# A change to a kernel

A Trainium2 kernel in raw Bass for eight cores. Each change is traced through the code before it is run; then its result is given, and at the end why.

## The inputs

From the reference program:

~~~python
D_MODEL = 2048
BATCH = 16
SEQ = 256
DEPTH = 1
DEC_BATCH = 4
DEC_SEQ = 2048
PAST_LEN = 256
GRID_W = 64
ATT_HEAD_DIM = 64
V_HEAD_DIM = 2 * ATT_HEAD_DIM
ATT_WIDTH = D_MODEL // 2
N_ATT_HEADS = ATT_WIDTH // V_HEAD_DIM
QK_WIDTH = N_ATT_HEADS * 2 * ATT_HEAD_DIM
SGU_WIDTH = D_MODEL // 2
SGU_GROUP_DIM = 128
N_SGU_GROUPS = SGU_WIDTH // SGU_GROUP_DIM
CHUNK = 128
MIX_WIDTH = ATT_WIDTH + SGU_WIDTH
IN_WIDTH = 2 * QK_WIDTH + ATT_WIDTH + 2 * SGU_WIDTH
D_FF = 4 * D_MODEL
Q_BLOCK = 128
ROPE_BASE = 10000.0
EPS = 1e-6
kernel_name = "hybrid_diffattn_sgu_dit_step"
def setup_inputs(seed: int = 0) -> dict:
    key = jax.random.key(seed)
    ks = jax.random.split(key, 24)
    f32 = jnp.float32
    nrm = lambda k, s, sc: jax.random.normal(k, s, f32) * sc
    L, D = DEPTH, D_MODEL
    return {
        "x_prompt": nrm(ks[0], (BATCH, SEQ, D), 1.0),
        "x_sample": nrm(ks[1], (DEC_BATCH, DEC_SEQ, D), 1.0),
        "cache_k": nrm(ks[2], (DEC_BATCH, L, PAST_LEN, N_ATT_HEADS, 2, ATT_HEAD_DIM), 1.0),
        "cache_v": nrm(ks[3], (DEC_BATCH, L, PAST_LEN, N_ATT_HEADS, V_HEAD_DIM), 1.0),
        "c": nrm(ks[4], (DEC_BATCH, D), 1.0),
        "c_ctx": nrm(ks[5], (D,), 1.0),
        "w_ada": nrm(ks[6], (L, D, 6 * D), 0.5 * D ** -0.5),
        "b_ada": nrm(ks[7], (L, 6 * D), 0.02),
        "norm1_w": 1.0 + nrm(ks[8], (L, D), 0.02),
        "norm2_w": 1.0 + nrm(ks[9], (L, D), 0.02),
        "w_in": nrm(ks[10], (L, D, IN_WIDTH), D ** -0.5),
        "q_norm_w": 1.0 + nrm(ks[11], (L, ATT_HEAD_DIM), 0.02),
        "k_norm_w": 1.0 + nrm(ks[12], (L, ATT_HEAD_DIM), 0.02),
        "lambda_q1": nrm(ks[13], (L, ATT_HEAD_DIM), 0.1),
        "lambda_k1": nrm(ks[14], (L, ATT_HEAD_DIM), 0.1),
        "lambda_q2": nrm(ks[15], (L, ATT_HEAD_DIM), 0.1),
        "lambda_k2": nrm(ks[16], (L, ATT_HEAD_DIM), 0.1),
        "subln_w": 1.0 + nrm(ks[17], (L, V_HEAD_DIM), 0.02),
        "sgu_norm_w": 1.0 + nrm(ks[18], (L, SGU_WIDTH), 0.02),
        "w_s": nrm(ks[19], (L, N_SGU_GROUPS, CHUNK, CHUNK), CHUNK ** -0.5),
        "b_s": 1.0 + nrm(ks[20], (L, N_SGU_GROUPS, CHUNK), 0.01),
        "w_o": nrm(ks[21], (L, MIX_WIDTH, D), MIX_WIDTH ** -0.5),
        "w_ff1": nrm(ks[22], (L, D, D_FF), D ** -0.5),
        "w_ff2": nrm(ks[23], (L, D_FF, D), D_FF ** -0.5),
    }
~~~

## The kernel

This version passes the check below. Parts that the changes do not touch are left out, as marked.

~~~python
import heapq
import math
from collections import deque
import numpy as np
import concourse.bass as bass
import concourse.mybir as mybir
from concourse.bass_utils import run_bass_kernel_spmd
F32 = mybir.dt.float32
BF16 = mybir.dt.bfloat16
AF = mybir.ActivationFunctionType
ALU = mybir.AluOpType
AX = mybir.AxisListType
D = 2048
# ... lines 14 to 17 left out
K = 1024
SB = 16512
# ... lines 20 to 26 left out
ADA_SLACK = 2000.0
# ... lines 28 to 46 left out
class Pool:
    def __init__(self, S, items=()):
        self.S = S
        self.free = deque(items)
        self.want = []
        self.held = set()
    def give(self, x):
        for r in self.want:
            if r[0] == "fix" and x in r[2]:
                r[2].discard(x)
                if not r[2]:
                    self.want.remove(r)
                    self.S.wake(r[3], None)
                return
        self.free.append(x)
        self.serve()
    def serve(self):
        while self.free:
            best = None
            for r in self.want:
                if r[0] == "any" and (best is None or r[1] < best[1]):
                    best = r
            if best is None:
                return
            self.want.remove(best)
            self.S.wake(best[3], self.free.popleft())
    def ask(self, th):
        self.S.seq += 1
        self.want.append(("any", (th.prio, self.S.seq), None, th))
        self.serve()
    def ask_fixed(self, th, items):
        missing = set(items)
        for x in items:
            if x in self.free:
                self.free.remove(x)
                missing.discard(x)
        if not missing:
            self.S.wake(th, None)
        else:
            self.want.append(("fix", 0, missing, th))
class Thread:
    __slots__ = ("gen", "prio", "end")
class Sched:
    def __init__(self, nc):
# ... lines 91 to 101 left out
        self.bank = [dict() for _ in range(8)]
# ... lines 103 to 113 left out
        self.mode = None
# ... lines 115 to 119 left out
    def sbuf(self, name, shape, dt, off):
        h = self.nc.alloc_sbuf_tensor_at(name, list(shape), dt, offset=off)
        a = h[:]
        size = 2 if dt == BF16 else 4
        row = int(np.prod(shape[1:]))
        assert off % 32 == 0 and off + row * size <= SBEND, (name, off)
        self.tens[a.tensor.name] = ("s", off, row, size)
        return a
# ... lines 128 to 131 left out
    def banks_of(self, ap):
        size = 2 if ap.dtype == BF16 else 4
        row = 16384 // size
        lo = ap.offset % row
        hi = lo + sum(st * (n - 1) for st, n in ap.ap[1:])
        return range(lo * size // 2048, hi * size // 2048 + 1)
    def grans(self, ap):
        key = (ap.tensor.name, ap.offset, ap.ap)
        g = self.cache.get(key)
        if g is None:
            kind, off, row, size = self.tens[ap.tensor.name]
# ... lines 143 to 153 left out
            lo = (off + offs * size) // 4
            hi = (off + (offs + inner) * size + 3) // 4
# ... lines 156 to 160 left out
    def add(self, eng, fn, reads=(), writes=(), key=None, dr=(), dw=()):
        dma = key is not None
        deps = set()
        sr, sw, banks = [], [], set()
        for a in reads:
            if self.tens[a.tensor.name][0] == "p":
                banks.update(self.banks_of(a))
            else:
                sr.append(self.grans(a))
        for a in writes:
            if self.tens[a.tensor.name][0] == "p":
                banks.update(self.banks_of(a))
            else:
                sw.append(self.grans(a))
        raw = set()
        for g in sr:
            raw.update(np.unique(self.lw[g]).tolist())
        for g in sw:
            raw.update(np.unique(self.lw[g]).tolist())
            for e in ENGS:
                if e != "pe" or eng != "pe" or dma:
                    deps.update(np.unique(self.lr[e][g]).tolist())
# ... lines 183 to 192 stand in the diff
            for e, n in self.bank[b].items():
                if e != eng:
                    deps.add(n)
        for k in dr:
            st = self.dram.get(k)
            if st:
                raw.add(st[0])
        for k in dw:
            st = self.dram.get(k)
            if st:
                deps.add(st[0])
                deps.update(st[1])
        if dma and key in self.dlast:
            deps.add(self.dlast[key])
        deps.discard(0)
        raw.discard(0)
        need = []
        for i in deps | raw:
# ... lines 211 to 260 left out
        for g in sw:
# ... lines 262 to 264 left out
        for b in banks:
            self.bank[b][eng] = i
        for k in dr:
            self.dram.setdefault(k, [0, []])[1].append(i)
        for k in dw:
# ... lines 270 to 274 left out
    def post(self, eng, cost, emit, lat, mode=None, nbytes=0, prio=None):
# ... lines 276 to 284 left out
        _, _, ev, cost, emit, lat, mode, nbytes = heapq.heappop(self.q[eng])
# ... lines 286 to 312 left out
    def dma_plan(self):
# ... lines 314 to 318 left out
        left = min(self.rings[k][0][0] / v for k, v in sh.items())
# ... lines 320 to 327 left out
        self.at(max(left, 0.0), tick)
    def wake(self, th, val):
        self.at(0, lambda: self.step(th, val))
    def spawn(self, gen, prio):
        th = Thread()
        th.gen, th.prio, th.end = gen, prio, Ev()
        self.live += 1
        self.wake(th, None)
        return th.end
    def step(self, th, val):
        while True:
# ... lines 339 to 362 left out
            left = [e for e in y if not e.done]
# ... lines 364 to 383 left out
    def mm(self, ops, mode="full", cost=None, prio=None):
# ... lines 385 to 411 left out
    def act(self, out, in_, func, bias=0.0, scale=1.0, accum=None):
        rd = [in_] + [x for x in (bias, scale) if not isinstance(x, float)]
# ... lines 414 to 417 left out
    def acts(self, ops, cost, table=()):
        def emit():
            if table:
                self.nc.scalar.preload_act_table_set(table[0])
            for out, in_, func, bias, scale in ops:
                rd = [in_] + [x for x in (bias, scale) if not isinstance(x, float)]
                self.add("act", lambda e: e.activation(out=out, in_=in_, func=func, bias=bias, scale=scale), reads=rd, writes=[out])
# ... lines 425 to 429 left out
    def tt(self, out, a, b, op, eng="dve"):
        if eng == "any":
            eng = self.pick({"dve": self.cdve((out, a, b), count(a), two=True), "pool": 150 + 2.5 * count(a)})
        cost = self.cdve((out, a, b), count(a), two=True) if eng == "dve" else 150 + 2.5 * count(a)
        return self.post(eng, cost, lambda: self.add(eng, lambda e: e.tensor_tensor(out=out, in0=a, in1=b, op=op),
                                                     reads=[a, b], writes=[out]), LAT[eng])
    def ts(self, out, a, s1, s2, op0, op1=ALU.bypass):
        rd = [a] + [x for x in (s1, s2) if x is not None and not isinstance(x, float)]
        kw = {} if s2 is None else {"op1": op1}
        return self.post("dve", self.cdve((out, a), count(a), scal=len(rd) - 1), lambda: self.add(
            "dve", lambda e: e.tensor_scalar(out=out, in0=a, scalar1=s1, scalar2=s2, op0=op0, **kw), reads=rd, writes=[out]), LAT["dve"])
    def affine(self, out, a, scale, bias):
        n = count(a)
        e = self.pick({"act": self.cact(n, 2 if bias is not None and scale is not None else 1), "dve": self.cdve((out, a), n, scal=2)})
        if scale is None:
            if e == "act":
                return self.act(out, a, AF.Identity, bias=bias)
            return self.ts(out, a, bias, None, ALU.add)
# ... lines 448 to 451 left out
        if bias is None:
            return self.ts(out, a, scale, None, ALU.mult)
        return self.ts(out, a, scale, bias, ALU.mult, ALU.add)
    def stt(self, out, a, s, b, op0, op1, accum=None):
        rd = [a, b] + ([s] if not isinstance(s, float) else [])
        kw = {} if accum is None else {"accum_out": accum}
        return self.post("dve", (140 + count(a)) / 0.96 + (85 if accum is not None else 0), lambda: self.add(
            "dve", lambda e: e.scalar_tensor_tensor(out=out, in0=a, scalar=s, in1=b, op0=op0, op1=op1, **kw),
            reads=rd, writes=[out] + ([accum] if accum is not None else [])), LAT["dve"])
    def copy(self, out, a, eng="any"):
        if eng == "any":
            eng = self.pick({"act": self.cact(count(a)), "dve": self.cdve((out, a), count(a))})
        if eng == "act":
            return self.act(out, a, AF.Copy)
        return self.post("dve", self.cdve((out, a), count(a)), lambda: self.add(
            "dve", lambda e: e.tensor_copy(out=out, in_=a), reads=[a], writes=[out]), LAT["dve"])
    def red(self, out, a):
        return self.post("dve", (140 + count(a)) / 0.96, lambda: self.add(
            "dve", lambda e: e.tensor_reduce(out=out, in_=a, axis=AX.X, op=ALU.add), reads=[a], writes=[out]), LAT["dve"])
    def recip(self, out, a):
        return self.post("dve", 200.0, lambda: self.add("dve", lambda e: e.reciprocal(out=out, in_=a), reads=[a], writes=[out]), LAT["dve"])
    def memset(self, a, v):
        return self.post("dve", (70 + count(a)) / 0.96, lambda: self.add("dve", lambda e: e.memset(a, v), writes=[a]), LAT["dve"])
    def load(self, out, src, key, cast=False, dr=(), prio=None, parts=1):
        if parts > 1:
            n = out.shape[1] // parts
            left = [parts]
            ev = Ev()
            def one():
                left[0] -= 1
                if not left[0]:
                    ev.fire()
            for i in range(parts):
                self.load(out[:, i * n:(i + 1) * n], src[:, i * n:(i + 1) * n], "%s_%d" % (key, i), cast, dr, prio).then(one)
            return ev
        eng = "pool" if cast else "sp"
        nb = 128 * count(src) * 4 if src.ap[0][1] == 128 else 4 * int(np.prod([n for _, n in src.ap]))
        return self.post(eng, 600.0 if cast else 450.0, lambda: self.add(
            eng, lambda e: e.dma_start(out=out, in_=src), writes=[out], key=key, dr=dr), 0, nbytes=nb, prio=prio)
    def store(self, dst, in_, key, dw=(), prio=None, rows=128):
        nb = rows * count(in_) * (2 if in_.dtype == BF16 else 4)
        return self.post("sp", 450.0, lambda: self.add(
            "sp", lambda e: e.dma_start(out=dst, in_=in_), reads=[in_], key=key, dw=dw), 0, nbytes=nb, prio=prio)
    def turn(self, out, in_, key, sbuf_src=True, dr=(), prio=None):
        n = count(out)
        return self.post("sp", 300.0 + 1.7 * n, lambda: self.add(
            "sp", lambda e: e.dma_start_transpose(out=out, in_=in_), reads=[in_] if sbuf_src else [], writes=[out], key=key, dr=dr),
# ... lines 499 to 505 left out
    return int(np.prod([n for _, n in ap.ap[1:]]))
def bview(ap, dims):
    return bass.AP(ap.tensor, ap.offset, [list(ap.ap[0])] + [list(d) for d in dims])
def flat(ap):
    n = len(ap.shape)
    if n == 2:
        return ap
    names = "abcd"[:n - 1]
    return ap.rearrange("p %s -> p (%s)" % (" ".join(names), " ".join(names)))
def build_program():
    nc = bass.Bass("TRN2", target_bir_lowering=False)
    def din(name, shape):
        return nc.dram_tensor(name, list(shape), F32, kind="ExternalInput").ap()
    def dout(name, shape):
        return nc.dram_tensor(name, list(shape), F32, kind="ExternalOutput").ap()
# ... lines 521 to 523 left out
    wa0 = din("wa0", [8, 128, 8192]); wa1 = din("wa1", [32, 128, 4096])
    bcol = din("bcol", [128, 4, 16, 2]); brow = din("brow", [16, 16, 32])
# ... lines 526 to 535 left out
    gsc = nc.dram_tensor("gsc", [2, 2, D], F32).ap()
    gpart = nc.dram_tensor("gpart", [2, 8, 4, 2, 256], F32).ap()
    attd = nc.dram_tensor("attd", [12, 128, 8, 128], BF16).ap()
    x1d = nc.dram_tensor("x1d", [12, 128, D], F32).ap()
    def xrows(tt):
        return xp[tt * 128:(tt + 1) * 128, :] if tt < 4 else xs[(tt - 4) * 128:(tt - 3) * 128, :]
    def yrows(tt):
        return yp[tt * 128:(tt + 1) * 128, :] if tt < 4 else ys[(tt - 4) * 128:(tt - 3) * 128, :]
    S = Sched(nc)
    PS = S.psum("ps")
    PSB = PS.bitcast(BF16)
    banks = Pool(S, range(8))
    def bank(j):
        return PS[:, j * 512:(j + 1) * 512]
    def bank16(j):
        return PSB[:, j * 1024:(j + 1) * 1024]
    o = [0]
    def const(name, shape, dt=F32):
        size = int(np.prod(shape[1:])) * (2 if dt == BF16 else 4)
        a = S.sbuf(name, shape, dt, SB + o[0])
        o[0] += (size + 31) // 32 * 32
        return a
    identb = const("identb", [128, 128], BF16)
    scT = const("scT", [128, 16, 32], BF16)
    A1 = const("A1", [128, 16, 2]); S1 = const("S1", [128, 16, 2])
    A2 = const("A2", [128, 16, 2]); S2 = const("S2", [128, 16, 2])
    nw_t = const("nw_t", [128, 2, 16, 2]); bcol_t = const("bcol_t", [128, 4, 16, 2])
    sel_t = const("sel_t", [128, 2]); subw = const("subw", [128, 128]); sgw = const("sgw", [128, 8])
    qkw_t = const("qkw_t", [128, 4, 64])
# ... lines 565 to 576 stand in the diff
    def hts(kc, tt, n=1):
        if tt < 12:
            return hT[:, kc, tt * 128:(tt + n) * 128]
        return hO[:, kc, (tt - 12) * 128:(tt - 12 + n) * 128]
    wring = [S.sbuf("wr%d" % i, [128, 16, 256], BF16, SB + (94 + 8 * i) * K) for i in range(3)]
    SLOT = 28864
    b0 = SB + 118 * K
    KT, QT, VV = [], [], []
    for i in range(2):
        b = b0 + i * SLOT
        KT.append(S.sbuf("KT%d" % i, [128, 22, 2, 128], BF16, b))
        QT.append(S.sbuf("QT%d" % i, [128, 12, 2, 128], BF16, b + 11264))
        VV.append(S.sbuf("VV%d" % i, [128, 22, 2, 130], BF16, b + 11264 + 6144))
    slot1 = b0 + SLOT
    z1 = b0 + 2 * SLOT
    p1 = z1 + 16 * K
    sqs = Pool(S, [S.sbuf("sq%d" % i, [128, 512], F32, z1 + i * 2048) for i in range(2)])
    t1s = Pool(S, [S.sbuf("t1", [128, 512], F32, z1 + 4096)])
    t2s = Pool(S, [S.sbuf("t2", [128, 512], F32, z1 + 6144)])
    kr = [S.sbuf("kr%d" % i, [128, 512], BF16, z1 + 8192 + i * 1024) for i in range(8)]
    krs = Pool(S, range(8))
    Pt = [S.sbuf("P%d" % i, [128, 2, 1024], BF16, p1 + i * 4096) for i in range(3)]
    Ps = Pool(S)
    modl = S.sbuf("modl", [128, 256], F32, p1 + 12 * K)
    ots = Pool(S, [S.sbuf("ot%d" % i, [128, 256], F32, p1 + (13 + i) * K) for i in range(2)])
    on = [S.sbuf("on%d" % i, [128, 256], BF16, p1 + 15 * K + i * 512) for i in range(4)]
    ons = Pool(S, range(4))
    ada = [S.sbuf("ada%d" % i, [128, 16, 512], BF16, b) for i, b in enumerate((SB + 62 * K, SB + 78 * K, b0))]
    adas = Pool(S, range(3))
    xt = [S.sbuf("xt%d" % i, [128, D], F32, b) for i, b in enumerate((p1, p1 + 8 * K, slot1))]
    xts = Pool(S, range(3))
    xn = [S.sbuf("xn%d" % i, [128, D], BF16, slot1 + (8 + 4 * i) * K) for i in range(5)]
    xns = Pool(S, range(5))
# ... lines 610 to 616 left out
    def evs(n):
        return [Ev() for _ in range(n)]
    def link(op, ev):
        op.then(ev.fire)
        return op
# ... lines 622 to 624 left out
    ada_ev, xev, xnev, raw_ev = [evs(4) for _ in range(8)], evs(20), evs(20), evs(EARLY)
    mod_ev, h_ev = evs(4), evs(4)
# ... lines 627 to 630 left out
    def loads0():
        def ada_load(u):
            j = yield adas
            adabuf[u] = j
            for i in range(4):
                c = slice(i * 2048, (i + 1) * 2048)
                link(S.load(flat(ada[j])[:, c], wa0[u][:, c], "big%d_%d" % (j, i), cast=True), ada_ev[u][i])
        def w_load(i):
            link(S.load(flat(wring[i]), wqkv[i], "wr%d" % i, cast=True, parts=4), W0["qkv"[i]])
        yield from ada_load(0)
        link(S.load(identb, ident, "ident", cast=True), ident_ev)
        yield from ada_load(1)
        w_load(0)
        yield from ada_load(2)
        w_load(1)
        for u in range(3, 8):
            yield from ada_load(u)
# ... lines 648 to 651 left out
    def loads1():
        yield link(S.load(cT_t, cT, "cT"), Ev())
        S.memset(epsc, EPS)
        a = S.memset(scT, 0.0)
        yield S.act(cE_t, cT_t, AF.Exp, scale=-1.0)
        yield S.act(cE_t, cE_t, AF.Ln, bias=1.0)
        yield [a, S.act(cE_t, cE_t, AF.Exp, scale=-1.0)]
        yield link(S.tt(scT[:, :, 0:2], cT_t, cE_t, ALU.mult), sc_ev)
    def x_loads():
        def one(tt):
# ... lines 662 to 664 left out
            link(S.load(xt[j], xrows(tt), "x%s%d" % ("q" if q else "", j), cast=q), xev[tt])
        for tt in range(2):
            yield from one(tt)
        yield [S.load(bcol_t, bcol, "bcol"), S.load(nw_t, nwc, "nwc"), S.load(sel_t, selsum, "sel")]
        const_ev.fire()
        for tt in range(2, EARLY):
            yield from one(tt)
        ops = [S.load(qkw_t, qkw, "qkw"), S.load(lam_t, lamv, "lamv"), S.load(subw, sublnw, "subw"), S.load(sgw, sgunw, "sgw"),
               S.load(tab_c, rcos, "rcos"), S.load(tab_s, rsin, "rsin")]
        S.spawn(tables(ops), 28)
        yield adabuf_ev
        for tt in range(EARLY, 20):
            yield from one(tt)
    def tables(ops):
        yield ops
        done = []
        for (dst, src, n, w) in ((cosq, tab_c, 8, 0), (cosk, tab_c, 16, 2), (sinq, tab_s, 8, 1), (sink, tab_s, 16, 3)):
            done.append(S.tt(dst, src[:, 0:n, :], qkw_t[:, w:w + 1, :].to_broadcast([128, n, 64]), ALU.mult))
        done.append(S.ts(subw, subw, 1.0 - LAM_INIT, None, ALU.mult))
        yield [S.tt(lam_p[:, j, :], lam_t[:, 2 * j, :], lam_t[:, 2 * j + 1, :], ALU.mult) for j in range(2)]
# ... lines 685 to 688 left out
        yield S.ts(neglam, neglam, -LAM_INIT, None, ALU.add)
# ... lines 690 to 692 left out
    def ada_mm(W, b, n, ks=range(16)):
        return S.mm([(b[32 * (kc % 4):32 * (kc % 4) + 32, 0:n], scT[:, kc, :], W[:, kc, :], kc < 4, kc >= 12) for kc in ks],
                    mode="col", cost=0.108 * n * len(ks))
    def ada_cols(mod, b, n, ch, k0, which):
        m = n // 128
        yield S.mm([(b[:, i * 2:i * 2 + 2], mod[:, i * 128:(i + 1) * 128], sel_t, i == 0, i == m - 1) for i in range(m)],
                   mode="f32", cost=110.0 * m)
        src = b[:, 0:2 * m].rearrange("p (k r) -> p k r", r=2)
        bc = bcol_t[:, 2 * which + ch, k0:k0 + m, :]
        A, B = (A1, S1) if which == 0 else (A2, S2)
        if ch == 0:
            yield S.tt(B[:, k0:k0 + m, :], src, bc, ALU.add)
        else:
            yield S.tt(modc[:, 0:m, :], src, bc, ALU.add)
            yield S.stt(A[:, k0:k0 + m, :], modc[:, 0:m, :], 1.0, nw_t[:, which, k0:k0 + m, :], ALU.add, ALU.mult)
    def ada0():
        yield [sc_ev, const_ev]
        for u in range(8):
            j = yield banks
            for i in range(4):
                yield ada_ev[u][i]
                op = ada_mm(ada[adabuf[u]], bank(j), 512, range(4 * i, 4 * i + 4))
# ... lines 715 to 726 left out
        yield S.act(xn[j], xt[b], AF.Square, accum=st[:, 0:1])
# ... lines 728 to 755 left out
    def late_group(t0, n):
        yield xnev[t0:t0 + n] + [mod_ev[3]]
        r = 0 if t0 < 4 else 1
        ends = []
# ... lines 760 to 784 left out
    def chain_qk(b, kind, t0, p, op):
# ... lines 786 to 805 left out
        if t0 < 4:
# ... lines 807 to 815 left out
            if kind == "k":
                kf = yield t2s
                for hf in range(2):
                    ops.append(S.tt(bview(kf[:, hf * 16:hf * 16 + 1], ((64, 8), (32, 2), (1, 16))),
                                    bview(sq[:, hf * 32:hf * 32 + 1], ((64, 8), (16, 2), (1, 16))),
                                    bview(qkw_t[:, wi, hf * 32:hf * 32 + 1], ((0, 8), (16, 2), (1, 16))), ALU.mult))
            yield ops
            sqs.give(sq)
            if kind == "k":
                S.store(sk[t0 * 128:(t0 + 2) * 128, p * 256:(p + 1) * 256].rearrange("(t p) n -> p t n", p=128),
                        kf.rearrange("p (t n) -> p t n", t=2), "sk").then(lambda: t2s.give(kf))
        else:
            sqs.give(sq)
            if not early:
                kj = yield krs
                yield S.tt(g8(kr[kj]), g8(z), rb, ALU.mult)
                banks.give(b)
# ... lines 833 to 839 left out
    def rope(zn, kind, ti, rb=None):
# ... lines 841 to 843 left out
        ops = [S.tt(bview(t1, ((256, 2), (64, 4), (1, 64))), bview(zn, ((256, 2), (64, 4), (1, 64))),
                    bview(ct[:, ti, :], ((64, 2), (0, 4), (1, 64))), ALU.mult)]
        d3 = ((256, 2), (64, 4), (1, 32))
        for hf in range(2):
            ops.append(S.tt(bview(t2[:, hf * 32:hf * 32 + 1], d3), bview(zn[:, 32 - hf * 32:33 - hf * 32], d3),
                            bview(sn[:, ti, hf * 32:hf * 32 + 1], ((64, 2), (0, 4), (1, 32))), ALU.mult))
        yield ops
        if rb is None:
            yield S.tt(zn, t1, t2, ALU.add, eng="any")
        else:
            yield S.tt(t1, t1, t2, ALU.add, eng="any")
            yield S.tt(zn.rearrange("p (g d) -> p g d", d=64), t1.rearrange("p (g d) -> p g d", d=64), rb, ALU.mult)
        t1s.give(t1)
        t2s.give(t2)
    def chain_v(b, t0, p, op):
# ... lines 859 to 863 left out
        if t0 < 4:
            vf = yield t2s
            yield S.copy(vf, bank(b))
            banks.give(b)
            yield S.copy(dst, v4(vf))
        else:
            yield S.copy(dst, v4(bank(b)))
            banks.give(b)
        VVev[p][t0 // 2].fire()
        if t0 < 4:
            S.store(sv_rows, vf.rearrange("p (t n) -> p t n", t=2), "sk").then(lambda: t2s.give(vf))
    def cached(p):
# ... lines 876 to 878 left out
        for t in range(2):
            ops.append(S.load(VV[s][:, 20 + t, :, 0:128], cv[t * 128:(t + 1) * 128, p * 256:(p + 1) * 256].rearrange("p (h d) -> p h d", d=128),
                              "cv%d" % t, cast=True))
        kj = yield krs
        ops.append(S.load(kr[kj].rearrange("p (t n) -> p t n", t=2), ck[:, p * 256:(p + 1) * 256].rearrange("(t p) n -> p t n", p=128),
                          "ck", cast=True))
# ... lines 885 to 892 left out
    def proj_bank(W, kind, t0, p):
        b = yield banks
        for i in range(2):
            for k0 in range(0, 16, 4):
                op = S.mm([(bank(b)[:, i * 256:(i + 1) * 256], hts(kc, t0 + i), W[:, kc, :], kc == 0, kc == 15) for kc in range(k0, k0 + 4)])
        spawn_chain(b, kind, t0, p, op)
        return op
    w_free = Pool(S)
    v0_end = Ev()
    def proj0():
        first = []
        for b in range(4):
            yield [h_ev[b], W0["q"], W0["k"]]
            if b == 0:
                for t0 in range(0, EARLY, 2):
                    for k in range(2):
                        j = yield banks
                        first.append((j, k, t0))
            for j, k, t0 in first:
                op = S.mm([(bank(j)[:, i * 256:(i + 1) * 256], hts(kc, t0 + i), wring[k][:, kc, :], b == 0 and kc == 0 and i == 0, kc == 15)
# ... lines 913 to 917 left out
        for t0 in range(0, EARLY, 2):
            yield from proj_bank(wring[2], "v", t0, 0)
        for t0 in range(EARLY, 20, 2):
            g = max(x for x in group_ev if x <= t0)
            yield group_ev[g]
            for k, kind in enumerate("qkv"):
                if kind == "q" and t0 >= 12:
                    continue
                op = yield from proj_bank(wring[k], kind, t0, 0)
# ... lines 927 to 938 left out
    def w_loads():
        for p, k in blocks:
            j = yield w_free
            wslot[p, k] = j
            link(S.load(flat(wring[j]), wg[k] if p == 4 else wqkv[3 * p + "qkv".index(k)], "wr%d" % j, cast=True, parts=4), wev[p, k])
    def proj(p):
        yield [proj_end[p - 1]]
        chains[p].append(S.spawn(cached(p), 21))
        for k in ORD:
            yield wev[p, k]
            j = wslot[p, k]
            for t0 in range(0, 12 if k == "q" else 20, 2):
                op = yield from proj_bank(wring[j], k, t0, p)
            op.then(lambda j=j: w_free.give(j))
        op.then(proj_end[p].fire)
    ada_end, ada_mm_end = Ev(), Ev()
    def ada1():
# ... lines 956 to 995 stand in the diff
    def finalize(h, q0, op):
        yield op
        st = yield stats
        ot = yield ots
        v = lambda m, i: O[m][:, i * 130:i * 130 + 128]
        c = lambda i: slice(i * 128, (i + 1) * 128)
        yield S.recip(st[:, 0:4].rearrange("p (m t) -> p m t", m=2), bview(PS[:, 4 * 512 + 128:4 * 512 + 129], ((512, 2), (130, 2))))
        a = S.tt(ot.rearrange("p (t d) -> p t d", d=128), bview(O[0], ((130, 2), (1, 128))), bview(st[:, 0:1], ((1, 2), (0, 128))), ALU.mult)
        yield [a, S.ts(st[:, 2:4], st[:, 2:4], neglam[:, 0:1], None, ALU.mult)]
        yield [S.stt(ot[:, c(i)], v(1, i), st[:, 2 + i:3 + i], ot[:, c(i)], ALU.mult, ALU.add) for i in range(2)]
        Otok.give(0)
        j = yield ons
        yield [S.stt(on[j][:, c(i)], ot[:, c(i)], 1.0, ot[:, c(i)], ALU.mult, ALU.mult, accum=st[:, 4 + i:5 + i]) for i in range(2)]
        yield rsqrt(st[:, 6:8], st[:, 4:6], 1.0 / 128)
        yield [S.stt(on[j][:, c(i)], ot[:, c(i)], st[:, 6 + i:7 + i], subw, ALU.mult, ALU.mult) for i in range(2)]
# ... lines 1011 to 1013 left out
        yield S.store(attd[t0:t0 + 2, :, h, :].rearrange("t p n -> p t n"), on[j].rearrange("p (t d) -> p t d", d=128), "on%d" % j,
                      dw=[("att", t0 + i, h) for i in range(2)])
        ons.give(j)
        att_ev[q0 // 256][h].fire()
    def attention(p):
        s = p % 2
        yield [sc_end[p - 1], QTev[p][0], tab_ev]
        if p == 0:
# ... lines 1022 to 1024 left out
            yield (banks, range(6))
# ... lines 1026 to 1064 left out
        for i0 in range(0, len(items), 4):
            its = items[i0:i0 + 4]
# ... lines 1067 to 1078 left out
            left = [2]
            def one():
                left[0] -= 1
                if left[0] == 0:
# ... lines 1083 to 1089 left out
        if p == 3:
            yield Stok
            for j in range(4):
                banks.give(j)
# ... lines 1094 to 1096 left out
        if p == 3:
            for j in (4, 5):
                banks.give(j)
        att_end[p].fire()
    rawa = S.sbuf("rawa", [128, 4, 1024], F32, SB + 126 * K)
    rawb = S.sbuf("rawb", [128, 8, 1024], F32, SB + 62 * K)
    raw = [rawa[:, i, :] for i in range(4)] + [rawb[:, i, :] for i in range(8)]
    gn = S.sbuf("gn", [128, 12, 1024], BF16, z1 - 24 * K)
    sguT = S.sbuf("sguT", [128, 8, NTOK], BF16, SB + 126 * K)
    wu_t = [S.sbuf("wu%d" % i, [128, 16, 128], BF16, z1 + i * 4 * K) for i in range(3)]
    wus = Pool(S, range(3))
    bs_t = S.sbuf("bs_t", [128, 8, 128], F32, z1 + 12 * K)
    wsb = S.sbuf("wsb", [128, 1024], BF16, p1)
# ... lines 1110 to 1115 stand in the diff
    wu_ev, gn_ev, wo_ev = evs(8), evs(3), evs(4)
    g_end, gelu_ev, u_end, mix_end, bs_ev, ln_ev = Ev(), Ev(), Ev(), Ev(), Ev(), Ev()
    g1_ev, g2_ev = Ev(), Ev()
    def gate_load(i, g):
        return S.load(g, bass.AP(gsc.tensor, i * 2 * D, [[0, 128], [D, 2], [1, D]]), "g%d" % i, cast=True,
                      dr=[("gsc", i, u, r) for u in range(8) for r in range(2)])
    def gates():
        yield [proj_end[3], att_end[2]]
        def out(j, t0, nb, op):
            yield op
            r = rawa[:, t0:t0 + 2, :] if t0 < 4 else rawb[:, t0 - 4:t0 - 2, :]
            yield S.copy(r[:, :, nb * 256:(nb + 1) * 256], bank(j).rearrange("p (t n) -> p t n", t=2))
            banks.give(j)
            rawd[t0][nb].fire()
            rawd[t0 + 1][nb].fire()
        ends = []
        for nb in range(4):
            yield wev[4, nb]
            w = wslot[4, nb]
            for t0 in range(0, 12, 2):
                j = yield banks
                for i in range(2):
                    for k0 in range(0, 16, 4):
                        op = S.mm([(bank(j)[:, i * 256:(i + 1) * 256], hts(kc, t0 + i), wring[w][:, kc, :], kc == 0, kc == 15) for kc in range(k0, k0 + 4)])
                ends.append(S.spawn(out(j, t0, nb, op), 24))
            op.then(lambda w=w: w_free.give(w))
        yield op
        link(S.load(flat(wo_t[0]), wo[0], "big0", cast=True, parts=8), wo_ev[0])
        yield ada_mm_end
        link(S.load(flat(wo_t[1]), wo[1], "big1", cast=True, parts=8), wo_ev[1])
        yield ends
        g_end.fire()
    def small_loads():
# ... lines 1149 to 1152 left out
        ops = [S.load(flat(bs_t), bsb, "bsb")]
        def first_gate():
            yield ada_end
            link(gate_load(0, g1_t), g1_ev)
        S.spawn(first_gate(), 17)
        yield [att_end[3]]
        yield ops + [S.load(wsb, wsT, "wsb", cast=True)]
# ... lines 1160 to 1164 left out
    def wu_go(gi, j):
        wubuf[gi] = j
        link(S.load(flat(wu_t[j]), wu[gi], "wu%d" % j, cast=True, parts=2), wu_ev[gi])
# ... lines 1168 to 1175 left out
    def g_norm():
# ... lines 1177 to 1179 left out
        for tb in range(3):
            sts = []
            def part(tt, st):
# ... lines 1183 to 1186 left out
                else:
                    yield S.stt(gn[:, tt, :], raw[tt], 1.0, raw[tt], ALU.mult, ALU.mult, accum=st[:, 2:3])
                yield S.ts(st[:, 3:4], st[:, 0:1], 1.0 / 1024, None, ALU.mult)
                yield S.tt(st[:, 4:5], st[:, 3:4], st[:, 3:4], ALU.mult)
                yield S.stt(st[:, 5:6], st[:, 2:3], 1.0 / 1024, st[:, 4:5], ALU.mult, ALU.subtract)
            ends = []
            for tt in range(tb * 4, tb * 4 + 4):
                st = yield stats
                sts.append(st)
                ends.append(S.spawn(part(tt, st), 15 + tb))
            yield ends
# ... lines 1198 to 1201 left out
            def tail(tt, st):
                yield S.ts(gn[:, tt, :], raw[tt], st[:, 3:4], st[:, 6:7], ALU.subtract, ALU.mult)
# ... lines 1204 to 1206 left out
            if tb:
                link(S.load(flat(wo_t[tb + 1]), wo[tb + 1], "big%d" % (tb + 1), cast=True, parts=8), wo_ev[tb + 1])
    def units():
        yield [g_end]
        mixes = []
        def u_unit(j, gi, tb, op):
            gu = sguT[:, gi, tb * 512:(tb + 1) * 512]
            yield [op, gelu_ev] + ([gn_ev[0]] if gi < 6 else [])
            e = S.act(gu, bank(j), AF.Gelu_apprx_tanh)
            yield e
            banks.give(j)
            yield [gn_ev[tb], bs_ev]
            j = yield banks
            yield S.mm([(bank(j)[:, i * 128:(i + 1) * 128], gn[:, tb * 4 + i, gi * 128:(gi + 1) * 128], wsb[:, gi * 128:(gi + 1) * 128],
                         i == 0, i == 3) for i in range(4)])
            tm = yield tms
            q4 = lambda a: a.rearrange("p (t n) -> p t n", t=4)
            yield S.stt(q4(tm), q4(bank(j)), sgw[:, gi:gi + 1], bview(bs_t[:, gi, :], ((0, 4), (1, 128))), ALU.mult, ALU.add)
            banks.give(j)
            yield S.tt(gu, tm, gu, ALU.mult)
            tms.give(tm)
        for gi in UORD:
            yield wu_ev[gi]
            for tb in range(3):
                j = yield banks
                for k0 in range(0, 16, 4):
                    op = S.mm([(bank(j), wu_t[wubuf[gi]][:, kc, :], hts(kc, tb * 4, 4), kc == 0, kc == 15) for kc in range(k0, k0 + 4)])
# ... lines 1234 to 1239 left out
    xw = [S.sbuf("xw%d" % i, [128, D], F32, z1 - (24 - 8 * i) * K) for i in range(3)]
    xws = Pool(S, range(3))
    att_t = [S.sbuf("at0", [128, 8, 128], BF16, p1 + 14 * K), hT[:, 0:8, 11 * 128:], hT[:, 8:16, 11 * 128:]]
    atts = Pool(S, range(1))
    xm = [S.sbuf("xm%d" % i, [128, D], BF16, z1 + i * 4 * K) for i in range(2)]
    xms = Pool(S, range(2))
    at_ev, xw_ev, x1_ev, h2_ev, h2raw = evs(12), evs(12), evs(12), evs(3), evs(12)
    atbuf, xwbuf = {}, {}
    wo_end = Ev()
    def wo_loads():
        yield gn_ev
        for tt in range(12):
# ... lines 1252 to 1254 left out
            link(S.turn(att_t[j], attd[tt].rearrange("p h d -> p (h d)"), "at%d" % j, sbuf_src=False, dr=[("att", tt, h) for h in range(8)]), at_ev[tt])
    def xw_loads():
        yield mix_end
        for tt in range(12):
            j = yield xws
            xwbuf[tt] = j
            link(S.load(xw[j], xrows(tt), "xw%d" % j), xw_ev[tt])
    def wo_thread():
        yield u_end
        def out(j, tt, nb, op):
# ... lines 1265 to 1267 left out
            tw = yield tms
            yield S.tt(tw, bank(j), g1_t[:, r, c], ALU.mult)
            banks.give(j)
            yield xw_ev[tt]
            b = xwbuf[tt]
            yield S.tt(xw[b][:, c], xw[b][:, c], tw, ALU.add)
            tms.give(tw)
        for tt in range(12):
            yield at_ev[tt]
            js = []
            for nb in range(4):
                yield wo_ev[nb]
                j = yield banks
                js.append(j)
                for k0 in range(0, 8, 4):
                    op = S.mm([(bank(j), att_t[atbuf[tt]][:, kc, :], wo_t[nb][:, kc, :], kc == 0, False) for kc in range(k0, k0 + 4)])
# ... lines 1284 to 1286 left out
            ends = []
            for nb in range(4):
                j = js[nb]
                for k0 in range(8, 16, 4):
                    op = S.mm([(bank(j), sguT[:, kc - 8, tt * 128:(tt + 1) * 128], wo_t[nb][:, kc, :], False, kc == 15) for kc in range(k0, k0 + 4)])
                ends.append(S.spawn(out(j, tt, nb, op), 20))
            norms.append(S.spawn(norm2(tt, ends), 18))
        op.then(wo_end.fire)
    norms = []
    def norm2(tt, ends):
        yield ends
# ... lines 1298 to 1302 left out
        sto = link(S.store(x1d[tt], xw[b], "x1d%d" % b, dw=[("x1", tt)]), x1_ev[tt])
        yield S.act(xm[j], xw[b], AF.Square, accum=st[:, 0:1])
# ... lines 1305 to 1310 left out
        h2raw[tt].fire()
    def mod2(tb):
        yield h2raw[tb * 4:tb * 4 + 4] + [ada_end]
        r = 0 if tb == 0 else 1
        yield [S.affine(hts(kc, tb * 4, 4), hts(kc, tb * 4, 4), A2[:, kc, r:r + 1], S2[:, kc, r:r + 1]) for kc in range(16)]
        h2_ev[tb].fire()
    def ln_again():
        yield mix_end
        yield S.table(LN_SET)
        ln_ev.fire()
    f0 = z1 + 8 * K
    wf_t = [S.sbuf("wf%d" % i, [128, 4096], BF16, f0 + 8 * K * i) for i in range(2)]
    wfs = Pool(S, range(2))
    acc = S.sbuf("acc", [128, 12, D], F32, SB + 62 * K)
    wf_t += [S.sbuf("wf%d" % (2 + i), [128, 4096], BF16, SB + (142 + 8 * i) * K) for i in range(2)]
    aT = S.sbuf("aT", [128, 8, NTOK], BF16, SB + 158 * K)
    order = []
    for rd in range(8):
# ... lines 1329 to 1356 stand in the diff
            yield op
            rl = yield tms
            yield S.act(rl, bank(j), AF.Relu)
            banks.give(j)
            yield S.tt(aT[:, fc, tb * 512:(tb + 1) * 512], rl, rl, ALU.mult)
            tms.give(rl)
# ... lines 1363 to 1377 stand in the diff
                seq += [(j, f, tb) for j in (2, 3) for f in range(2) for tb in range(3)]
            else:
                seq = [(j, f, tb) for j in range(4) for f in range(2) for tb in range(3)]
            last = {u[0]: i for i, u in enumerate(seq)}
            a_ev = {}
            for i, (j, f, tb) in enumerate(seq):
                k = ("1", rd, j)
                yield [wf_ev[k]] + ([h2_ev[tb]] if rd == 0 else [])
                W = wf_t[wfbuf[k]].rearrange("p (k n) -> p k n", k=16)
                b = yield banks
                for k0 in range(0, 16, 8):
                    op = S.mm([(bank(b), W[:, kc, f * 128:(f + 1) * 128], h2T[:, kc, tb * 512:(tb + 1) * 512], kc == 0, kc == 15)
                               for kc in range(k0, k0 + 8)])
                a_ev[j * 2 + f, tb] = S.spawn(out1(b, j * 2 + f, tb, op), 20)
                if last[j] == i:
                    op.then(lent[k].fire if k in lent else lambda k=k: wfs.give(wfbuf[k]))
            for nb in range(4):
                k = ("2", rd, nb)
                yield wf_ev[k]
                W = wf_t[wfbuf[k]].rearrange("p (k n) -> p k n", k=8)
                for tt in range(12):
                    if nb == 0 and tt % 4 == 0:
                        yield [a_ev[fc, tt // 4] for fc in range(8)]
                    b = yield banks
                    op = S.mm([(bank(b), aT[:, fc, tt * 128:(tt + 1) * 128], W[:, fc, :], fc == 0, fc == 7) for fc in range(8)])
                    S.spawn(out2(b, rd, nb, tt, op), 20)
# ... lines 1404 to 1411 left out
    for tt in range(20):
        S.spawn(norm_x(tt), 20)
    for tt in range(EARLY):
# ... lines 1415 to 1421 left out
    for p in range(1, 4):
        S.spawn(proj(p), 30)
    for p in range(4):
        S.spawn(attention(p), 10)
    S.spawn(gates(), 32)
    S.spawn(small_loads(), 17)
    S.spawn(g_norm(), 15)
    S.spawn(units(), 34)
    S.spawn(wo_loads(), 17)
    S.spawn(xw_loads(), 17)
    S.spawn(wo_thread(), 36)
    S.spawn(ln_again(), 17)
# ... lines 1434 to 1440 stand in the diff
    return nc
PM = np.arange(64).reshape(2, 2, 16).transpose(1, 0, 2).reshape(64)
PR = np.arange(64).reshape(2, 32)[::-1].reshape(64)
def _rope(order):
    freqs = (10000.0 ** (-np.arange(16, dtype=np.float32) / 16)).astype(np.float32)
    ar = (order // 64).astype(np.float32)[:, None] * freqs
    ac = (order % 64).astype(np.float32)[:, None] * freqs
    ang = np.concatenate([ar, ar, ac, ac], axis=-1)
    cos = np.cos(ang).astype(np.float32)
    sin = np.sin(ang).astype(np.float32)
    sgn = np.concatenate([-np.ones(16), np.ones(16), -np.ones(16), np.ones(16)]).astype(np.float32)
    lay = lambda a: np.ascontiguousarray(a[:, PM].reshape(16, 128, 64).transpose(1, 0, 2))
# ... lines 1453 to 1457 left out
def kernel(x_prompt, x_sample, cache_k, cache_v, c, c_ctx, w_ada, b_ada, norm1_w, norm2_w, w_in,
# ... lines 1459 to 1470 left out
    wa1 = np.concatenate([_pack(wa[:, ch * D:(ch + 1) * D], 256) for ch in (3, 4, 2, 5)])
# ... lines 1472 to 1478 left out
    shared = {
        "wa0": np.ascontiguousarray(wa0), "wa1": wa1,
        "bcol": np.ascontiguousarray(np.stack([colr(ba[j]) for j in (0, 1, 3, 4)], axis=1)),
        "brow": np.ascontiguousarray(np.stack([np.stack([ba[j].reshape(8, 8, 32)] * 2, axis=1) for j in (2, 5)]).reshape(16, 16, 32).transpose(1, 0, 2)),
# ... lines 1483 to 1499 left out
        order = np.concatenate([own, oth])
# ... lines 1501 to 1527 left out
~~~

## The check

Each version is built for the chip and then run in the instruction-level simulator with its race detector on. The run must end, and the outputs must be finite and agree with the reference within bounds. A version can fail by a data race, a semaphore race, a deadlock, NaN or inf, wrong values, a read of memory that it has not written, or a refusal by the build. The simulator fills memory that was never written with NaN and refuses most reads of bytes that still belong to an earlier tile.

## Change 1, to the kernel above

~~~diff
--- before.py
+++ after.py
@@ -183,10 +183,13 @@
         if self.dreads and sw:
             keep = []
             for g, n in self.dreads:
-                hit = any(np.intersect1d(g, w, assume_unique=True).size for w in sw if w[0] <= g[-1] and g[0] <= w[-1])
-                if hit:
-                    deps.add(n)
-                else:
+                for w in sw:
+                    if g.size and w[0] <= g[-1] and g[0] <= w[-1]:
+                        left = np.setdiff1d(g, w, assume_unique=True)
+                        if left.size < g.size:
+                            deps.add(n)
+                            g = left
+                if g.size:
                     keep.append((g, n))
             self.dreads = keep
         for b in banks:
@@ -565,12 +568,12 @@
     neglam = const("neglam", [128, 1]); epsc = const("epsc", [128, 1])
     gp = const("gp", [16, 4, 32])
     gsts = Pool(S, [const("gst%d" % i, [16, 32]) for i in range(2)])
+    brs = [const("br%d" % i, [16, 32]) for i in range(2)]
     stats = Pool(S, [const("st%d" % i, [128, 8]) for i in range(24)])
     modc = const("modc", [128, 4, 2])
     assert o[0] <= 6 * K, o[0]
     cosq = S.sbuf("cosq", [128, 8, 64], BF16, SB + 6 * K); sinq = S.sbuf("sinq", [128, 8, 64], BF16, SB + 7 * K)
     cosk = S.sbuf("cosk", [128, 16, 64], BF16, SB + 8 * K); sink = S.sbuf("sink", [128, 16, 64], BF16, SB + 10 * K)
-    brw = S.sbuf("brw", [16, 16, 32], F32, SB + 12 * K)
     hT = S.sbuf("hT", [128, 16, NTOK], BF16, SB + 14 * K)
     h2T = hT
     hO = S.sbuf("hO", [128, 16, 1024], BF16, SB + 62 * K)
@@ -956,40 +959,47 @@
         def row_sums(c, u, stores):
             yield stores
             yield gtok
-            yield S.load(gp, bass.AP(gpart.tensor, (c * 8 + u) * 2048, [[32, 16], [512, 4], [1, 32]]), "gp", dr=[("gp", c, u, r) for r in range(2)])
+            b = brs[u % 2]
+            yield [S.load(b, brow[:, c * 8 + u, :], "br%d" % (u % 2)), S.load(gp, bass.AP(gpart.tensor, (c * 8 + u) * 2048, [[32, 16], [512, 4], [1, 32]]), "gp", dr=[("gp", c, u, r) for r in range(2)])]
             gst = yield gsts
             yield S.red(gst, bview(gp, ((1, 32), (32, 4))))
             gtok.give(0)
-            yield S.tt(gst, gst, brw[:, c * 8 + u, :], ALU.add)
+            yield S.tt(gst, gst, b, ALU.add)
             yield [S.store(gsc[c, r, u * 256:(u + 1) * 256].rearrange("(b n) -> b n", n=32), gst[r * 8:r * 8 + 8, :], "gst%d" % r,
                            dw=[("gsc", c, u, r)], rows=8) for r in range(2)]
             gsts.give(gst)
         gtok = Pool(S, [0])
         ends = []
+        def tiles(i0, i1, w, name, m):
+            nxt = S.load(flat(w), wa1[i0], name, cast=True, parts=4)
+            for i in range(i0, i1):
+                chunk, u = divmod(i, 8)
+                ld = nxt
+                yield ld
+                yield ADA_SLACK
+                j = yield banks
+                yield ada_mm(w, bank(j), 256)
+                if i < i1 - 1:
+                    nxt = S.load(flat(w), wa1[i + 1], name, cast=True, parts=4)
+                yield S.copy(m, bank(j)[:, 0:256])
+                if chunk < 2:
+                    yield from ada_cols(m, bank(j), 256, chunk, u * 2, 1)
+                    banks.give(j)
+                else:
+                    banks.give(j)
+                    stores = [S.store(gpart[chunk - 2, u, :, r, :], m[r::32, :], "gp%d" % r, dw=[("gp", chunk - 2, u, r)], rows=4) for r in range(2)]
+                    ends.append(S.spawn(row_sums(chunk - 2, u, stores), 16))
+                    yield stores
         yield v0_end
-        nxt = S.load(flat(wring[2]), wa1[0], "wr2", cast=True, parts=4)
-        ends.append(S.load(brw, brow, "brw"))
-        for i in range(32):
-            chunk, u = divmod(i, 8)
-            ld = nxt
-            yield ld
-            yield ADA_SLACK
-            j = yield banks
-            yield ada_mm(wring[2], bank(j), 256)
-            if i < 31:
-                nxt = S.load(flat(wring[2]), wa1[i + 1], "wr2", cast=True, parts=4)
-            yield S.copy(modl, bank(j)[:, 0:256])
-            if chunk < 2:
-                yield from ada_cols(modl, bank(j), 256, chunk, u * 2, 1)
-                banks.give(j)
-            else:
-                banks.give(j)
-                stores = [S.store(gpart[chunk - 2, u, :, r, :], modl[r::32, :], "gp%d" % r, dw=[("gp", chunk - 2, u, r)], rows=4) for r in range(2)]
-                ends.append(S.spawn(row_sums(chunk - 2, u, stores), 16))
-                yield stores
+        yield from tiles(0, 24, wring[2], "wr2", modl)
         ada_mm_end.fire()
         yield ends
         ada_end.fire()
+        yield wo_end
+        yield h2raw
+        yield from tiles(24, 32, g2w, "g2w", modf)
+        yield ends
+        link(gate_load(1, g2_t), g2_ev)
     att_ev = [evs(8) for _ in range(6)]
     Stok, Otok = Pool(S, [0]), Pool(S, [0])
     O = [bank(4), bank(5)]
@@ -1110,6 +1120,9 @@
     tms = Pool(S, [S.sbuf("tm%d" % i, [128, 512], F32, p1 + 8 * K + i * 2048) for i in range(3)])
     g1_t = S.sbuf("g1_t", [128, 2, D], BF16, SB + 6 * K)
     g2_t = S.sbuf("g2_t", [128, 2, D], BF16, SB + 6 * K)
+    g2w = S.sbuf("g2w", [128, 16, 256], BF16, SB + 6 * K)
+    modf = S.sbuf("modf", [128, 256], F32, p1 + 14 * K)
+    x1b = S.sbuf("x1b", [128, 512], F32, p1 + 15 * K)
     wo_t = [S.sbuf("wo%d" % i, [128, 16, 512], BF16, SB + (62 + 16 * ((i + 2) % 4)) * K) for i in range(4)]
     UORD = (6, 7, 0, 1, 2, 3, 4, 5)
     rawd = [evs(4) for _ in range(12)]
@@ -1329,28 +1342,20 @@
         order += [("1", rd, j) for j in range(4)] + [("2", rd, j) for j in range(4)]
     wf_ev = {k: Ev() for k in order}
     wfbuf = {}
-    acc_ev = evs(12)
+    x1t = Pool(S, [0])
+    FOLD = 3
     lent = {}
     def wf_loads():
         yield mix_end
         for k in order:
             if k[1] == 0 and k[0] == "1" and k[2] >= 2:
-                yield wo_end
+                yield [wo_end] + h2raw
                 j = k[2]
                 lent[k] = Ev()
             else:
                 j = yield wfs
             wfbuf[k] = j
             link(S.load(wf_t[j], (wf1 if k[0] == "1" else wf2)[k[1] * 4 + k[2]], "wf%d" % j, cast=True), wf_ev[k])
-    def acc_loads():
-        yield [wo_end]
-        yield norms
-        link(gate_load(1, g2_t), g2_ev)
-        for tt in range(12):
-            if tt >= 10:
-                yield lent["1", 0, tt - 8]
-            yield x1_ev[tt]
-            link(S.load(acc[:, tt, :], x1d[tt], "acc%d" % tt, dr=[("x1", tt)]), acc_ev[tt])
     def ff():
         yield wo_end
         def out1(j, fc, tb, op):
@@ -1363,15 +1368,29 @@
         def out2(j, rd, nb, tt, op):
             r = 0 if tt < 4 else 1
             c = slice(nb * 512, (nb + 1) * 512)
-            yield [op, g2_ev]
-            tf = yield tms
-            yield S.tt(tf, bank(j), g2_t[:, r, c], ALU.mult)
-            banks.give(j)
-            yield acc_ev[tt]
-            yield S.tt(acc[:, tt, c], acc[:, tt, c], tf, ALU.add)
-            tms.give(tf)
-            if rd == 7:
-                S.store(yrows(tt)[:, c], acc[:, tt, c], "acc%d" % tt)
+            fold = FOLD + tt % 4
+            yield op
+            if rd == 0:
+                yield S.copy(acc[:, tt, c], bank(j))
+                banks.give(j)
+            elif rd <= fold:
+                yield S.tt(acc[:, tt, c], acc[:, tt, c], bank(j), ALU.add)
+                banks.give(j)
+                if rd == fold:
+                    yield [g2_ev, x1_ev[tt]]
+                    yield x1t
+                    ld = S.load(x1b, x1d[tt, :, c], "x1b", dr=[("x1", tt)])
+                    yield [ld, S.tt(acc[:, tt, c], acc[:, tt, c], g2_t[:, r, c], ALU.mult)]
+                    yield S.tt(acc[:, tt, c], acc[:, tt, c], x1b, ALU.add)
+                    x1t.give(0)
+            else:
+                tf = yield tms
+                yield S.tt(tf, bank(j), g2_t[:, r, c], ALU.mult)
+                banks.give(j)
+                yield S.tt(acc[:, tt, c], acc[:, tt, c], tf, ALU.add)
+                tms.give(tf)
+                if rd == 7:
+                    S.store(yrows(tt)[:, c], acc[:, tt, c], "acc%d" % tt)
         for rd in range(8):
             if rd == 0:
                 seq = [(j, f, tb) for j in (0, 1) for f in range(2) for tb in (0, 1)] + [(j, f, 2) for j in (0, 1) for f in range(2)]
@@ -1434,7 +1453,6 @@
     for tb in range(3):
         S.spawn(mod2(tb), 17)
     S.spawn(wf_loads(), 17)
-    S.spawn(acc_loads(), 17)
     S.spawn(ff(), 38)
     S.run()
     S.wait_all_stores([k for k in S.dlast if k[:3] == "acc" or k[:2] == "sk"])
~~~

### Trace

1. Hunks in order.
 - `add`: a DMA read record in `dreads` now loses only the granules that a write covers.
 - Constants: `brs` (two `[16,32]` fp32) added; `brw` at SB+12K removed.
 - `ada1`: bias loaded per unit under keys `br0`, `br1`. Tiles 0..23 stay on `wring[2]`/`modl`. Tiles 24..31 move after `wo_end` and `h2raw`, on `g2w`/`modf`, followed by `gate_load(1, g2_t)`.
 - New buffers: `g2w` SB+6K, `modf` p1+14K, `x1b` p1+15K.
 - `acc_ev` and `acc_loads` removed; pool `x1t`, `FOLD = 3`; loads of `wf_t[2]`, `wf_t[3]` also wait for `h2raw`.
 - `out2`: copy in round 0, raw adds up to `fold`, gate and residual at `fold`, gated adds later.
 - Spawn of `acc_loads` removed.

2. Does `assert o[0] <= 6 * K` hold? Bytes, each rounded to 32: identb 256, scT 1024, A1/S1/A2/S2 512, nw_t 256, bcol_t 512, sel_t 32, subw 512, sgw 32, qkw_t 1024, neglam 32, epsc 32, gp 512, gst 256, br 256, stats 768, modc 32. Total 6048, which is 96 under 6144.

3. Top of SBUF. z1 = 16512 + 120832 + 57728 = 195072 and p1 = 211456. `modf` covers 225792..226816 and `x1b` 226816..228864. `on[3]` ends at p1+15K+2048 = 228864, the same byte, so `x1b` stays within a bound that `SBEND` already admits. Both offsets are multiples of 32.

4. Can the `dreads` rewrite drop an edge? A hit still adds `n`. Covered granules leave the record, but a later writer of them picks up the first writer through `raw.update(np.unique(self.lw[g]))`, and that writer waited for `n`. Uncovered granules are now kept, whereas before they were discarded. `g[-1]` is guarded by `g.size`. Edges are only gained; the `x1d` store reading `xw[0]` (SB+150.375K..158.375K) now orders `wf3`, `aT` and `acc[:,11]` writers separately.

5. Can `brs[u % 2]` be reloaded before it is used? Unit 0 takes `gtok`, loads br0, runs `S.red`, gives `gtok`, and posts `S.tt(gst, gst, b)` in the same step. Unit 1 loads br1. Unit 2 reloads br0 only after unit 1's two loads and its `red` are done; that `red` is posted to DVE after unit 0's `tt`, at the same priority 16. Unit 7 uses br1 in the same way. The load then finds the DVE reader in `self.lr[e][g]`. Units arrive in order because `tiles` ends each trip with `yield stores`. Source `brow[:, c*8+u, :]` is `[16,32]`, index at most 15, matching `b`.

6. Who needs tiles 24..31? `wa1` is packed as chunks `(3, 4, 2, 5)`. `mod2` reads A2/S2 from tiles 0..15. `gate_load(0)` reads `gsc[0]` from tiles 16..23. Both lie before `ada_end.fire()`. Only `gsc[1]` comes from 24..31, and its reader follows the second `yield ends`. Events already done in `ends` are filtered by `left = [e for e in y if not e.done]`.

7. `ada_mm_end` and `ada_end` fire earlier. `wo_t[1]` (SB+110K..126K) still follows the last gate matmul and `[proj_end[3], att_end[2]]` in `gates`; the last use of `wring[2]` by `ada1` is tile 23, yielded before the fire. `g1_t` overlays the rope tables at SB+6K..12K and loads after `ada_end` inside `small_loads`. The guard ahead of `first_gate` is in lines 1149 to 1152, left out. The printed line at that point loads `bs_t` at z1+12K, over `kr[4..7]`, which the rope chains use.

8. `g2w`, `g1_t`, `g2_t` share SB+6K..14K, each 8192 bytes. `g1_t` is read in `wo_thread.out`; `norm2` starts with `yield ends` and ends with `h2raw[tt].fire()`, so `yield h2raw` puts the `g2w` load after all 48 reads. Tile 24: load, `ada_mm` yielded, load of 25 posted with a PE-read edge. Tile 31: `i < i1 - 1` is false, no reload. `g2_t` is loaded after that last matmul. Casting loads go on the pool queue, which the Trainium skill ("DMA: Bandwidth & Descriptors") requires for a cast.

9. `modf` and `x1b` overlay `at0` (p1+14K..16K), whose readers are the wo matmuls, all posted before the op that fires `wo_end`. `tms` ends at p1+14K and `wf_t[1]` at p1+8K, so neither is touched. `modf` is fully written by `S.copy(m, bank(j)[:, 0:256])` before `m[r::32, :]` is stored; `x1b` is read only after `ld`.

10. First write of `acc` (SB+62K..158K). Round 0 copies every `(nb, tt)` slice, 4 × 12, so no slice is read unwritten. The removed waits were `wo_end`, `norms`, `lent` and `x1_ev`. `ff` still begins with `yield wo_end`, covering `wo_t` and `sguT`. `acc[:,10]` and `acc[:,11]` overlay `wf2`, `wf3`: the copy follows `op`, an ff2 matmul behind `a_ev[fc, 2]` for all 8 `fc`, posted after every ff1 matmul of round 0, and the tracker adds the PE-read edge. That `a_ev` also implies `h2_ev[2]`, hence all norms that use `xw[0]`. `x1_ev[tt]` moves to the fold.

11. Arithmetic. tt=0: fold 3; acc = (p0+p1+p2+p3)·g2 + x1, then rounds 4..7 add p·g2. tt=6: fold 5. tt=11: fold 6, round 7 adds and stores. Largest fold is 6, so the `rd == 7` store is always reached. Each DVE op has at most one PSUM input, `bank(j)`; the default engine of `S.tt` is `dve`, never pool.

12. Can a round after `fold` overtake the fold? The `else` branch waits neither for `g2_ev` nor for the fold of its slice. A round is (24·16 + 48·8) matmuls of 512 columns, about 166 µs at 216 ns. The first fold is in the second half of round 3, roughly 580 µs after `wo_end`; the first ungated `g2_t` read is in round 4. The eight gate tiles move 2 MiB each plus a 2 µs slack, on the order of 100 to 200 µs beside the `wf` loads. Folds per round: 3 tiles × 4 `nb`, each one 256 KiB load under `x1t`, and the same slice returns a full round later. Emission order is therefore gate load, fold, later adds, and the tracker turns that order into semaphore edges on `g2_t` and `acc`.

13. Cycles. The fold gives its bank before `yield [g2_ev, x1_ev[tt]]`, so `tiles` can obtain banks. `h2raw` depends on nothing in `ff`, so the longer wait in `wf_loads` resolves. `x1t` is returned on every path. DMA keys grow by six net (`br0`, `br1`, `g2w_0..3`, `x1b`, less `brw`); their semaphore allocation is left out.

14. Weighing. No fault follows from the printed lines. Space fits by 96 bytes, and every overlay has an event in front of it. The riskiest new access is the load of `g2w` over `g1_t`, closed by `yield h2raw`; next is the ungated `g2_t` read after the fold, closed by one round of margin behind `yield [g2_ev, x1_ev[tt]]`. Remaining risk lies in the unseen guard of step 7 and in shifted schedule timing. The forecast is a pass.

Verdict before the run: it passes the check (chance of passing: 77 in 100).

### Result

The version passed the check. It also gave the right result on a Trainium2 chip.

## Why change 1 passed

A near version failed with a data race:

~~~text
RaceCondition: Single-core race (core 0)
WRITE(wf3_173) without proper synchronization with prior op READ(xw0_163) that updates d_x1d0 to 64, but this WRITE only waited on d_x1d0 >= 48. Both are SDMA packets (numbered per (queue, engine) ring, over the whole run, in the order their producers registered them): prior is packets on HWDGE queue of SP (qSPDynamicHW) engines 0,1,2,3,4,5,6,7,8,9,10,11,12,13,14,15 (#239 on engine 0); current is packets on SWDGE queue 0 (qPoolDynamic) engines 0,1,2,3,4,5,6,7,8,9,10,11,12,13,14,15 (#276 on engine 0): different DMA queues, and nothing but a waited semaphore orders packets across queues. Remedy: [cut]
[cut]
~~~

From that version to this one:

~~~diff
--- before.py
+++ after.py
@@ -184,8 +184,11 @@
             keep = []
             for g, n in self.dreads:
-                hit = any(np.intersect1d(g, w, assume_unique=True).size for w in sw if w[0] <= g[-1] and g[0] <= w[-1])
-                if hit:
-                    deps.add(n)
-                else:
+                for w in sw:
+                    if g.size and w[0] <= g[-1] and g[0] <= w[-1]:
+                        left = np.setdiff1d(g, w, assume_unique=True)
+                        if left.size < g.size:
+                            deps.add(n)
+                            g = left
+                if g.size:
                     keep.append((g, n))
             self.dreads = keep
~~~

The weakest spot is the load of `wf_t[3]` (SB+150K..158K) over `xw[0]` (SB+150.375K..158.375K), which the store `S.store(x1d[tt], xw[b], ...)` reads. Scheduler events such as `h2raw` fix only emission order. By the code, a wait comes from `add`, here through `dreads`.

The old code dropped a whole record at the first overlapping write. `aT` starts at SB+158K, so `out1`'s write of `aT[:, 0, 0:512]` covers only the last 384 bytes of `xw[0]`. It is likely this write that removed the record; the message does not name it. `wf3_173` then waited for `d_x1d0 >= 48`, three stores of 16, and missed the fourth, 64.

The message and the Trainium skill ("DMA: Bandwidth & Descriptors") agree on the rule: only a waited completion semaphore orders two DMAs on different queues.

The old `dreads` also stands in the original kernel. There `wf3` waited only on `wo_end`, so it was likely emitted before the first `aT` write and still found the record; this is inferred, though the original does pass the check. `yield [wo_end] + h2raw` delays it.

The fix is `left = np.setdiff1d(g, w, assume_unique=True)` with `keep.append((g, n))`. The other 7808 bytes stay recorded, so `wf3` gets `deps.add(n)`.

The trace in hindsight. No step's conclusion is found false. Step 4 decided it: it names the `x1d` store on `xw[0]` ordering `wf3`, `aT` and `acc[:,11]` writers separately, the edge whose absence the near version reports. It did not link this to the new `h2raw` wait in `wf_loads`. Its word separately is loose for `acc[:,11]`: the `aT` and `wf3` writes before it use up the record, so that copy is ordered through `wf3`'s write in `lw`. Step 14 ranked the `g2w` load as riskiest and left this pair out. Steps 3, 7 and 13 rested on left-out lines (`SBEND`, the guard before `first_gate`, semaphore allocation), step 12 on estimated timing. The pass settles these for this schedule: the build fits, `g1_t` does not clobber the rope tables, and the gate load and folds precede the later adds.

To carry over. When a change delays a DMA write into bytes that an earlier DMA store reads, check whether another buffer's partial overlap is now emitted in between. Then check that the dependency tracker keeps the uncovered part of the read record.
